# A change to a kernel

A Trainium2 kernel in Tile. Each change is traced through the code before it is run; then its result is given, and at the end why.

## The inputs

From the reference program:

~~~python
D_MODEL = 1024
BATCH = 1
SEQ = 2048
DEPTH = 2
GRID_W = 64
CTX_LEN = 256
D_CHUNK = D_MODEL // 4
D_ATTN = D_MODEL // 2
D_LRU = D_MODEL // 4
D_MIX = D_CHUNK + D_ATTN + D_LRU
CHUNK = 128
A_GROUPS = 4
A_GDIM = D_CHUNK // A_GROUPS
HEAD_DIM = 64
N_HEADS = D_ATTN // HEAD_DIM
N_KV_HEADS = N_HEADS // 4
GQA_GROUP = N_HEADS // N_KV_HEADS
D_KV = N_KV_HEADS * HEAD_DIM
Q_BLOCK = 128
ROPE_THETA = 10000.0
LRU_BLOCKS = 4
LRU_BDIM = D_LRU // LRU_BLOCKS
CONV_W = 4
LRU_C = 8.0
N_DIR = 2
IN_SPLITS = (D_CHUNK, D_CHUNK, D_CHUNK,
             D_ATTN, D_KV, D_KV, D_ATTN,
             D_LRU, D_LRU)
IN_OFFSETS = tuple(int(s) for s in np.cumsum(IN_SPLITS)[:-1])
D_IN = int(sum(IN_SPLITS))
ALPHA = (2.0 * DEPTH) ** 0.25
BETA = (8.0 * DEPTH) ** -0.25
LN_EPS = 1e-6
RMS_EPS = 1e-6
kernel_name = "hybrid_parallel_groups_dit_block"
_first_inputs = setup_inputs
_narrow_inputs = setup_inputs
~~~

The reference program's inputs, by name, type and shape:

~~~text
x: float32 [1, 2048, 1024]
c: float32 [1, 1024]
ctx: float32 [1, 256, 1024]
c_ctx: float32 [1024]
w_ada: float32 [2, 1024, 3072]
b_ada: float32 [2, 3072]
w_in: float32 [2, 1024, 2560]
a_norm_g: float32 [2, 256]
a_norm_b: float32 [2, 256]
a_ws: float32 [2, 4, 128, 128]
a_bs: float32 [2, 4, 128]
q_norm_g: float32 [2, 64]
k_norm_g: float32 [2, 64]
conv_w: float32 [2, 4, 256]
conv_b: float32 [2, 256]
lru_wr: float32 [2, 2, 4, 64, 64]
lru_br: float32 [2, 2, 256]
lru_wi: float32 [2, 2, 4, 64, 64]
lru_bi: float32 [2, 2, 256]
lru_lam: float32 [2, 2, 256]
w_o: float32 [2, 1024, 1024]
ln_g: float32 [2, 1024]
ln_b: float32 [2, 1024]
~~~

## The kernel

This version passes the check below. Parts that the changes do not touch are left out, as marked.

~~~python
import math
from contextlib import ExitStack
import concourse.bass as bass
import concourse.tile as tile
from concourse import mybir
from concourse._compat import with_exitstack
F32 = mybir.dt.float32
F16 = mybir.dt.float16
BF16 = mybir.dt.bfloat16
I32 = mybir.dt.int32
AF = mybir.ActivationFunctionType
OP = mybir.AluOpType
AX = mybir.AxisListType.X
PSUM = bass.MemoryType.PSUM
DRAM = bass.MemoryType.DRAM
D = 1024
KC = 8
SEQ = 2048
CTX = 256
TB = 256
NB = 1 + SEQ // TB
# ... lines 22 to 27 left out
def rows_bcast(src, n, parts=128):
    return bass.AP(tensor=src.tensor, offset=src.offset, ap=[[0, parts], [1, n]])
@with_exitstack
def tile_hybrid_groups(
    ctx: ExitStack, tc: tile.TileContext,
    x, c, ctxt, c_ctx, w_ada, b_ada, w_in, a_norm_g, a_norm_b, a_ws, a_bs,
    q_norm_g, k_norm_g, conv_w, conv_b, lru_wr, lru_br, lru_wi, lru_bi, lru_lam,
    w_o, ln_g, ln_b, rope, out,
):
    nc = tc.nc
    DEPTH = w_in.shape[0]
    V, S, G, T = nc.vector, nc.scalar, nc.gpsimd, nc.tensor
# ... lines 40 to 53 stand in the diff
    x1_d = dr.tile([SEQ, D], F32, name="x1_d")
    c1_d = dr.tile([CTX, D], F32, name="c1_d")
    KK = cst.tile([128, 2, NKT, 128], F16, name="KK")
# ... lines 57 to 101 stand in the diff
        wh = pool.tile([128, KC, w], F16, name=f"wh_{g}")
        wl = pool.tile([128, KC, w], F16, name=f"wl_{g}")
        Wt[l][g] = (wh, wl)
        for k in range(KC):
            wf = stage()
            nc.sync.dma_start(wf, w_in[l, k * 128:(k + 1) * 128, c0:c0 + w])
            if k % 2:
                S.activation(wh[:, k], wf, AF.Copy, scale=WS)
            else:
                G.tensor_scalar(wh[:, k], wf, WS, 1.0, op0=OP.mult, op1=OP.mult)
            V.scalar_tensor_tensor(wl[:, k], wf, WS, wh[:, k], op0=OP.mult, op1=OP.subtract)
            yield
    Wt = [{} for _ in range(DEPTH)]
    def pump(gens, n):
        while n and gens:
            try:
                next(gens[0])
                n -= 1
            except StopIteration:
                gens.pop(0)
    def layer(l):
        last = l == DEPTH - 1
        x_src = x[0] if l == 0 else x1_d
        c_src = ctxt[0] if l == 0 else c1_d
        x_dst = out[0] if last else x1_d
# ... lines 127 to 132 stand in the diff
        lp = lctx.enter_context(tc.tile_pool(name=f"lp{l}", bufs=1))
        hbl = [None, None]
        hbc = lp.tile([128, 2], F32, name="hbc")
        def z_phase():
            st = ExitStack()
# ... lines 138 to 215 stand in the diff
                cnt[0] += 1
                return zp.tile([128, 512], F32, name="wf", tag=t, bufs=2 if t in ("gt1", "lra", "sag") else 1)
            order = ["cc", "ag", "kv", "uv", "bg"]
            def ada_gate():
                for h in range(2):
                    ps = pp.tile([2, 512], F32, name="gtp", tag="zps", bufs=4)
                    c0 = 2 * D + h * 512
                    for k in range(KC):
                        w = zp.tile([128, 512], F32, name="wga", tag="xm", bufs=2)
                        nc.sync.dma_start(w, w_ada[l, k * 128:(k + 1) * 128, c0:c0 + 512])
                        yield
                        T.matmul(ps, vcs[:, k], w, start=(k == 0), stop=(k == KC - 1))
                    bt = zp.tile([2, 512], F32, name="gbt", tag="sbg")
# ... lines 229 to 238 stand in the diff
                n = TB
                rx = rxb[b]
                xr = zp.tile([128, 2, n], F32, name="xr", tag="xr")
                for cc in range(2):
                    V.tensor_scalar(xr[:, cc], rx[:, cc, 0:n], pc[:, 12 + cc:13 + cc], pc[:, 20 + cc:21 + cc],
# ... lines 244 to 254 left out
                for d in range(2):
                    gt = []
# ... lines 257 to 273 left out
                    th = zp.tile([128, 2, n], F32, name="th", tag="th")
                    S.activation(th, r, AF.Tanh)
                    a = zp.tile([128, 2, n], F32, name="lra", tag="lra", bufs=2)
                    S.activation(a, r, AF.Exp, scale=-1.0)
                    S.activation(r, a, AF.Square)
                    V.scalar_tensor_tensor(th, r, 1.0, th, op0=OP.add, op1=OP.mult)
                    S.activation(th, th, AF.Sqrt)
                    G.tensor_tensor(ig, ig, xr, op=OP.mult)
# ... lines 282 to 288 stand in the diff
                                                 0.0 if b == 0 else hfl[cc], op0=OP.mult, op1=OP.add)
                            hfl[cc] = hc[:, cc:cc + 1]
                        V.tensor_copy(hc, h[:, :, n - 1])
                        if full(b):
# ... lines 293 to 307 left out
            xT = {}
            side = []
            def start(g):
                if next(g, 0) is None:
                    side.append(g)
# ... lines 313 to 315 left out
                        side.remove(g)
            def prep(b):
                ci = 0 if b else 1
# ... lines 319 to 339 stand in the diff
                                     scale=adaT[l][1][:, k, ci:ci + 1])
                    ks = slice(2 * k2, 2 * k2 + 2)
                    G.tensor_scalar(xh[:, ks], xm, 1.0, 1.0, op0=OP.mult, op1=OP.mult)
                    V.tensor_tensor(xl[:, ks], xm, xh[:, ks], op=OP.subtract)
                xT[b] = (xh, xl)
            def nat(xT_b, t, g, c0=0):
                xh, xl = xT_b
# ... lines 347 to 349 left out
                ts = slice(t * 128, (t + 1) * 128)
# ... lines 351 to 355 left out
            def gmlp(b, uv, sag):
# ... lines 357 to 363 left out
                for t in range(2):
                    V.tensor_scalar(uv[:, t, 256:512], uv[:, t, 256:512], mv[:, t, 0:1], rv[:, t:t + 1],
                                    op0=OP.subtract, op1=OP.mult)
# ... lines 367 to 375 stand in the diff
                    yield
                ga = pp.tile([128, 4, 2, 64], F32, name="ga", tag="zps", bufs=4)
                for g in range(4):
                    gs = slice(g * 64, (g + 1) * 64)
                    T.matmul(ga[:, g], wsh[:, g], vh[:, :, gs], start=True, stop=False)
                    T.matmul(ga[:, g], wsh[:, g], vl[:, :, gs], start=False, stop=False)
                    T.matmul(ga[:, g], wsl[:, g], vh[:, :, gs], start=False, stop=True)
                for g in range(4):
                    gs = slice(g * 64, (g + 1) * 64)
                    V.scalar_tensor_tensor(sag[:, :, gs], ga[:, g], bs[:, g:g + 1], sag[:, :, gs],
                                           op0=OP.add, op1=OP.mult)
                yield
                yield
                yt = pp.tile([128, 2, n], F32, name="yt", tag="tr", bufs=2)
# ... lines 390 to 396 stand in the diff
            def heads(b, qk, ss):
                h0 = 0 if full(b) else 8
                nh = 10 - h0
# ... lines 400 to 407 left out
                for t in range(2):
# ... lines 409 to 411 left out
                    t1 = zp.tile([128, 10, 64], F32, name="t1", tag="t1")
# ... lines 413 to 416 left out
                    else:
                        rp = zp.tile([128, 2, 64], F32, name="rp", tag="rp")
                        r0 = (b - 1) * TB + t * 128
# ... lines 420 to 425 left out
                        t2 = zp.tile([128, 10, 64], F32, name="t2", tag="t2")
# ... lines 427 to 448 left out
                for t in range(2):
                    yield
                    kt = 2 * b + t
                    ts = slice(t * 128, (t + 1) * 128)
# ... lines 453 to 464 left out
                if full(b):
                    nc.sync.dma_start(QSd[b], QS)
            def block(b, bi):
                xh, xl = xTb = xT.pop(b)
                if bi + 1 < NB:
# ... lines 470 to 476 stand in the diff
                    cs = slice(cc * 128, (cc + 1) * 128)
                    for k in range(KC):
                        T.matmul(ps, wh[:, k, cs], xh[:, k], start=(k == 0), stop=False)
                        T.matmul(ps, wh[:, k, cs], xl[:, k], start=False, stop=False)
                        T.matmul(ps, wl[:, k, cs], xh[:, k], start=False, stop=(k == KC - 1))
# ... lines 482 to 485 left out
                    if cc == 1:
                        if b <= 1:
                            V.memset(rx[:, :, 0:2], 0.0)
                        else:
                            V.tensor_copy(rx[:, :, 0:2], rxb[b - 1][:, :, n:n + 2])
# ... lines 491 to 497 stand in the diff
                    if cc % 2:
                        tick()
                if full(b):
                    nc.sync.dma_start(LRd[b][1], sg)
                qk = [zp.tile([128, 10, 64], F32, name=f"qk{t}", tag="qk", bufs=2) for t in range(2)]
                ss = zp.tile([128, 2, 10], F32, name="ss", tag="ss")
                if full(b):
                    sag = zp.tile([128, 2, 256], F32, name="sag", tag="sag", bufs=2)
# ... lines 506 to 513 left out
                for t in range(2):
                    kt = 2 * b + t
                    c0 = 0 if full(b) else 256
# ... lines 517 to 528 left out
                if full(b):
# ... lines 530 to 535 left out
                    for t in range(2):
                        sbg = zp.tile([128, 512], F32, name="sbg", tag="sbg")
                        ps = nat(xTb, t, "bg")
                        S.activation(sbg, ps, AF.Silu, scale=IW)
                        nc.sync.dma_start(SBd[b][:, t], sbg)
# ... lines 541 to 547 stand in the diff
                    block(b, bi)
                    while bi + 1 < NB and border[bi + 1] not in xT:
                        tick()
# ... lines 551 to 560 stand in the diff
                        nc.sync.dma_start(lr[:, 0:3], LRd[b][0:3, :, cc].rearrange("a p t -> p a t"))
                        hb = lr[:, 2]
                    else:
                        nc.sync.dma_start(lr, LRd[b][:, :, cc].rearrange("a p t -> p a t"))
                        hb = p.tile([128, TB], F32, name="hb", tag=f"hb{cc}", bufs=2)
                        V.tensor_tensor_scan(hb[:, ::-1], lr[:, 2, ::-1], lr[:, 3, ::-1], hbl[cc],
                                             op0=OP.mult, op1=OP.add)
# ... lines 568 to 582 stand in the diff
            def wo_prep():
                for k in range(KC):
                    wf = p.tile([128, D], F32, name="wof", tag="xw", bufs=2)
                    nc.sync.dma_start(wf, w_o[l, k * 128:(k + 1) * 128])
                    yield
                    S.activation(OH[:, k], wf, AF.Copy, scale=WS)
                    V.scalar_tensor_tensor(OL[:, k], wf, WS, OH[:, k], op0=OP.mult, op1=OP.subtract)
                    yield
# ... lines 591 to 604 left out
            blk, sbs, yas = {}, {}, {}
# ... lines 606 to 612 left out
                sb = p.tile([128, 2, 512], F32, name="asb", tag="asb", bufs=2)
                nc.sync.dma_start(sb, SBd[b])
                sbs[b] = sb
# ... lines 616 to 622 stand in the diff
                    load(b)
                QS, QB = blk[b]
                kv = h // 4
                nk = CTX + SEQ if b else CTX
                mz = MZ[u % 3]
                for t in range(2):
                    pm = p.tile([128, 5], F32, name="pm", tag="pm", bufs=4)
                    i = 0
                    for k0 in range(0, nk, 512):
                        w = min(512, nk - k0)
                        ps = pp.tile([128, 512], F32, name="sps", tag="sps", bufs=3)
# ... lines 634 to 637 left out
                        if i < 5 or t == 0:
                            yield
                    V.tensor_reduce(mz[:, t, 64:65], pm[:, :i], axis=AX, op=OP.max, negate=True)
                for _ in range(5):
                    yield
                mp = pp.tile([65, TB], F32, name="mp", tag="sps", bufs=3)
# ... lines 644 to 696 stand in the diff
                b, h = units[u]
                QS, QB = blk[b]
                kv = h // 4
# ... lines 700 to 714 left out
            def attend(u, j):
# ... lines 716 to 722 left out
                for i in range(2):
                    kt = 2 * j + i
                    for t in range(2):
                        ts = slice(t * 128, (t + 1) * 128)
# ... lines 727 to 744 left out
                for t in range(2):
                    hs = slice(h * 64, (h + 1) * 64)
                    V.scalar_tensor_tensor(yB[:, t, hs], ol[:, t], rc[:, t:t + 1], sb[:, t, hs],
                                           op0=OP.mult, op1=OP.mult)
                if h == 7:
                    wos.append(wo(b))
            def wo(b):
# ... lines 752 to 764 stand in the diff
                            T.transpose(ps[:, i, t * 128:(t + 1) * 128], yB[:, t, cc * 128:(cc + 1) * 128], idF)
                    cs = slice(2 * c2, 2 * c2 + 2)
                    S.activation(yt[:, 0, cs], ps, AF.Copy, scale=ysc(b))
                    V.scalar_tensor_tensor(yt[:, 1, cs], ps, ysc(b), yt[:, 0, cs], op0=OP.mult, op1=OP.subtract)
                    yield
                    yield
                def chunk(hl, k, ts):
                    if k < 2:
# ... lines 773 to 779 stand in the diff
                    nc.scalar.dma_start(xt, src[ts])
                    r = p.tile([128, D], F32, name="r", tag="r", bufs=2)
# ... lines 782 to 788 stand in the diff
                            T.matmul(ps, chunk(1, k, ts), OH[:, k, ns], start=False, stop=(k == 5))
                            if k != 5:
                                yield
                        V.tensor_tensor(r[:, ns], ps, gB[:, ci, ns], op=OP.mult)
                        V.scalar_tensor_tensor(r[:, ns], xt[:, ns], ALPHA, r[:, ns], op0=OP.mult, op1=OP.add)
# ... lines 794 to 801 left out
                    V.tensor_scalar(nm, mv[:, 0:1], rv, -1.0, op0=OP.mult, op1=OP.mult)
                    S.activation(r, r, AF.Identity, bias=nm, scale=rv)
                    G.tensor_tensor(r, r, lng, op=OP.mult)
                    G.tensor_tensor(r, r, lnb, op=OP.add)
# ... lines 806 to 811 stand in the diff
            mx = [maxp(u) for u in range(len(units))]
            def upto(u):
                while len(units) - len(mx) <= u and mx:
                    try:
                        next(mx[0])
                    except StopIteration:
                        mx.pop(0)
            fill = []
# ... lines 820 to 826 stand in the diff
                        yield
                rights.close()
                for a in prep:
                    yield
# ... lines 831 to 837 stand in the diff
                                                                        tag="xw", bufs=2)):
# ... lines 839 to 844 stand in the diff
                for s in range(len(steps) + LAG):
                    if s < len(steps):
# ... lines 847 to 850 left out
                        if len(units) - len(mx) < u + LOOK:
                            due += 16.0 / 9
                            n = int(due)
                            due -= n
                            pump(mx, n)
# ... lines 856 to 872 stand in the diff
_INS = ['x', 'c', 'ctx', 'c_ctx', 'w_ada', 'b_ada', 'w_in', 'a_norm_g', 'a_norm_b', 'a_ws', 'a_bs',
        'q_norm_g', 'k_norm_g', 'conv_w', 'conv_b', 'lru_wr', 'lru_br', 'lru_wi', 'lru_bi', 'lru_lam',
        'w_o', 'ln_g', 'ln_b']
_OUTS = [((1, 2048, 1024), 'float32')]
def rope_table(n=SEQ, grid_w=64, theta=10000.0, nf=16):
# ... lines 878 to 881 left out
    for half, idx in enumerate((pos // grid_w, pos % grid_w)):
        ang = idx.astype(np.float32)[:, None] * inv
# ... lines 884 to 887 left out
def kernel(**inputs):
# ... lines 889 to 895 left out
    for name in _INS + ["rope"]:
        a = rope_table() if name == "rope" else _np.ascontiguousarray(inputs[name])
        arrays[f"in_{name}_dram"] = a
        args.append(nc.dram_tensor(f"in_{name}_dram", a.shape, _mybir.dt.from_np(a.dtype), kind="ExternalInput").ap())
    for i, (shape, dtype) in enumerate(_OUTS):
        dt = _mybir.dt.from_np(_np.dtype(dtype))
        args.append(nc.dram_tensor(f"out_{i}_dram", shape, dt, kind="ExternalOutput").ap())
# ... lines 903 to 906 left out
~~~

## The check

Each version is built for the chip and then run in the instruction-level simulator with its race detector on. The run must end, and the outputs must be finite and agree with the reference within bounds. A version can fail by a data race, a semaphore race, a deadlock, NaN or inf, wrong values, a read of memory that it has not written, or a refusal by the build. The simulator fills memory that was never written with NaN and refuses most reads of bytes that still belong to an earlier tile. Tile gives a tile its slot at its first write; tiles of one tag take their slots in the order in which the code first writes them, while other ready work may be reordered; a deadlock over slots is found when the kernel is built.

## Change 1, to the kernel above

~~~diff
--- before.py
+++ after.py
@@ -40,14 +40,8 @@
     cst = ctx.enter_context(tc.tile_pool(name="cst", bufs=1))
     dr = ctx.enter_context(tc.tile_pool(name="dr", bufs=1, space=DRAM))
     idF = cst.tile([128, 128], F32, name="idF")
-    with tc.tile_pool(name="io", bufs=1) as p:
-        iot = p.tile([128, 128], I32, name="iot")
-        G.iota(iot, pattern=[[1, 128]], base=0, channel_multiplier=-1)
-        V.tensor_scalar(idF, iot, 0.0, None, op0=OP.is_equal)
     idH = cst.tile([128, 128], F16, name="idH")
-    V.tensor_copy(idH, idF)
     nhalf = cst.tile([128, 32], F32, name="nhalf")
-    V.memset(nhalf, -0.5)
     vcs = cst.tile([128, KC, 2], F32, name="vcs")
     adaT = [[cst.tile([128, KC, 2], F32, name=f"adaT{l}{j}") for j in range(2)] for l in range(DEPTH)]
     gate_d = [dr.tile([2, D], F32, name=f"gate_d{l}") for l in range(DEPTH)]
@@ -57,45 +51,53 @@
     KB = cst.tile([65, 2, NKT, 128], F16, name="KB")
     VX = cst.tile([128, NKT, 2, 130], F16, name="VX")
     MZ = [cst.tile([128, 2, 65], F16, name=f"MZ{i}") for i in range(3)]
-    V.memset(KB[64:65], 1.0)
-    V.memset(VX[:, :, :, 128:129], 1.0)
-    for m in MZ:
-        V.memset(m, 0.0)
     def rsq(pool, dst, src, scale, eps, n):
         t = pool.tile([128, n], F32, name="rsq_t", tag=f"rsq{n}", bufs=2)
         G.tensor_scalar(t, src, scale, eps, op0=OP.mult, op1=OP.add)
         G.tensor_tensor(dst, t, nhalf[:, :n], op=OP.pow)
-    with tc.tile_pool(name="c0", bufs=1) as p, tc.tile_pool(name="c0p", bufs=1, space=PSUM) as pp:
-        craw = p.tile([16, 128], F32, name="craw")
-        nc.sync.dma_start(craw[0:8], c.rearrange("o (k p) -> (o k) p", p=128))
-        nc.sync.dma_start(craw[8:16], c_ctx.rearrange("(k p) -> k p", p=128))
-        S.activation(craw, craw, AF.Silu)
-        cps = pp.tile([128, 2, KC], F32, name="cps")
-        T.transpose(cps.rearrange("p i k -> p (i k)"), craw, idF[:16, :16])
-        V.tensor_copy(vcs, cps.rearrange("p i k -> p k i"))
-    def ada(l, js):
-        with tc.tile_pool(name=f"ada{l}_{js[0]}", bufs=1, reuse_waits="tile") as p, \
-                tc.tile_pool(name=f"adap{l}_{js[0]}", bufs=1, space=PSUM, reuse_waits="tile") as pp:
-            for j in js:
-                acc = pp.tile([2, 2, 512], F32, name="acc", tag="acc", bufs=2)
+    def consts_late():
+        V.memset(nhalf, -0.5)
+        V.tensor_copy(idH, idF)
+        V.memset(VX[:, :, :, 128:129], 1.0)
+        for m in MZ:
+            V.memset(m, 0.0)
+        G.memset(KB[64:65], 1.0)
+    def ada_start():
+        with tc.tile_pool(name="c0", bufs=1) as p, tc.tile_pool(name="c0p", bufs=1, space=PSUM) as pp:
+            craw = p.tile([16, 128], F32, name="craw")
+            nc.scalar.dma_start(craw[0:8], c.rearrange("o (k p) -> (o k) p", p=128))
+            nc.scalar.dma_start(craw[8:16], c_ctx.rearrange("(k p) -> k p", p=128))
+            ws = []
+            for j in range(2):
                 for k in range(KC):
-                    w = p.tile([128, 2, 512], F32, name="wada", tag="wada", bufs=4)
-                    nc.sync.dma_start(w, w_ada[l, k * 128:(k + 1) * 128, j * D:(j + 1) * D]
+                    w = p.tile([128, 2, 512], F32, name=f"wada{j}{k}")
+                    nc.sync.dma_start(w, w_ada[0, k * 128:(k + 1) * 128, j * D:(j + 1) * D]
                                       .rearrange("p (a b) -> p a b", b=512))
+                    ws.append(w)
+            bts = []
+            for j in range(2):
+                bt = p.tile([2, D], F32, name=f"bt{j}")
+                nc.scalar.dma_start(bt, rows_bcast(b_ada[0, j * D:(j + 1) * D], D, 2))
+                bts.append(bt)
+            iot = p.tile([128, 128], I32, name="iot")
+            G.iota(iot, pattern=[[1, 128]], base=0, channel_multiplier=-1)
+            V.tensor_scalar(idF, iot, 0.0, None, op0=OP.is_equal)
+            S.activation(craw, craw, AF.Silu)
+            cps = pp.tile([128, 2, KC], F32, name="cps")
+            T.transpose(cps.rearrange("p i k -> p (i k)"), craw, idF[:16, :16])
+            V.tensor_copy(vcs, cps.rearrange("p i k -> p k i"))
+            for j in range(2):
+                acc = pp.tile([2, 2, 512], F32, name=f"acc{j}")
+                for k in range(KC):
                     for n in range(2):
-                        T.matmul(acc[:, n], vcs[:, k], w[:, n], start=(k == 0), stop=(k == KC - 1))
-                bt = p.tile([2, D], F32, name="bt", tag="bt", bufs=2)
-                nc.scalar.dma_start(bt, rows_bcast(b_ada[l, j * D:(j + 1) * D], D, 2))
-                row = p.tile([2, D], F32, name="row", tag="row", bufs=2)
-                V.scalar_tensor_tensor(row, acc.rearrange("p a b -> p (a b)"), 1.0 if j == 1 else 0.0,
-                                       bt, op0=OP.add, op1=OP.add)
-                if j == 2:
-                    nc.sync.dma_start(gate_d[l], row)
-                else:
-                    tp = pp.tile([128, KC, 2], F32, name="tp", tag="tp", bufs=2)
-                    for k in range(KC):
-                        T.transpose(tp[:, k], row[:, k * 128:(k + 1) * 128], idF[:2, :2])
-                    V.tensor_copy(adaT[l][j], tp)
+                        T.matmul(acc[:, n], vcs[:, k], ws[j * KC + k][:, n], start=(k == 0), stop=(k == KC - 1))
+                row = p.tile([2, D], F32, name=f"row{j}")
+                V.scalar_tensor_tensor(row, acc.rearrange("p a b -> p (a b)"), float(j), bts[j],
+                                       op0=OP.add, op1=OP.add)
+                tp = pp.tile([128, KC, 2], F32, name=f"tp{j}")
+                for k in range(KC):
+                    T.transpose(tp[:, k], row[:, k * 128:(k + 1) * 128], idF[:2, :2])
+                V.tensor_copy(adaT[0][j], tp)
     GRP = {"uv": (0, 512), "ag": (512, 512), "kv": (1024, 512), "bg": (1536, 512), "cc": (2048, 512)}
     def load_w(l, g, pool, stage):
         c0, w = GRP[g]
@@ -127,6 +129,7 @@
         QSd = [dr.tile([128, 8, TB], F16, name=f"QSd{l}_{b}") for b in range(NB)]
         SBd = [dr.tile([128, 2, 512], F32, name=f"SBd{l}_{b}") for b in range(NB)]
         YAd = [dr.tile([128, 2, 2, TB], F16, name=f"YAd{l}_{b}") for b in range(NB)]
+        YCd = [dr.tile([128, 2, 2, TB], F16, name=f"YCd{l}_{b}") for b in range(NB)]
         LRd = [dr.tile([4, 128, 2, TB], F32, name=f"LRd{l}_{b}") for b in range(NB)]
         full = lambda b: b > 0 or not last
         ysc = lambda b: 2.0 ** -4 if b else 2.0 ** -8
@@ -138,78 +141,7 @@
             wp = st.enter_context(tc.tile_pool(name=f"zw{l}", bufs=1, reuse_waits="tile"))
             zp = st.enter_context(tc.tile_pool(name=f"zp{l}", bufs=1, reuse_waits="tile"))
             pp = st.enter_context(tc.tile_pool(name=f"zps{l}", bufs=1, space=PSUM, reuse_waits="tile"))
-            prow = wp.tile([22, 128], F32, name="prow")
-            nc.scalar.dma_start(prow[0:4], lru_lam[l].rearrange("d (a p) -> (d a) p", p=128))
-            nc.scalar.dma_start(prow[4:8], lru_br[l].rearrange("d (a p) -> (d a) p", p=128))
-            nc.scalar.dma_start(prow[8:12], lru_bi[l].rearrange("d (a p) -> (d a) p", p=128))
-            nc.scalar.dma_start(prow[12:20], conv_w[l].rearrange("d (a p) -> (d a) p", p=128))
-            nc.scalar.dma_start(prow[20:22], conv_b[l].rearrange("(a p) -> a p", p=128))
-            tps = pp.tile([128, 512], F32, name="tps", tag="tr", bufs=2)
-            T.transpose(tps[:, 0:22], prow, idF[:22, :22])
-            pc = wp.tile([128, 22], F32, name="pc")
-            V.tensor_copy(pc, tps[:, 0:22])
-            sp = wp.tile([128, 4], F32, name="sp")
-            t0 = wp.tile([128, 4], F32, name="t0")
-            t1 = wp.tile([128, 4], F32, name="t1")
-            t2 = wp.tile([128, 4], F32, name="t2")
-            t3 = wp.tile([128, 4], F32, name="t3")
-            S.activation(t0, pc[:, 0:4], AF.Abs)
-            S.activation(t0, t0, AF.Exp, scale=-1.0)
-            V.tensor_scalar(t1, t0, 2.0, None, op0=OP.add)
-            V.reciprocal(t1, t1)
-            V.tensor_tensor(t1, t1, t0, op=OP.mult)
-            V.tensor_tensor(t2, t1, t1, op=OP.mult)
-            V.memset(t3, 1.0 / 17)
-            for i in range(7, -1, -1):
-                V.tensor_tensor(t3, t3, t2, op=OP.mult)
-                V.tensor_scalar(t3, t3, 1.0 / (2 * i + 1), None, op0=OP.add)
-            V.tensor_tensor(t3, t3, t1, op=OP.mult)
-            V.tensor_scalar(t3, t3, 2.0, None, op0=OP.mult)
-            V.tensor_scalar(t0, pc[:, 0:4], -1.0, 0.0, op0=OP.mult, op1=OP.max)
-            V.tensor_tensor(t3, t3, t0, op=OP.add)
-            V.tensor_scalar(sp, t3, 8.0, None, op0=OP.mult)
-            lwf = zp.tile([128, 2, 2, 2, 128], F32, name="lwf", tag="xn", bufs=2)
-            V.memset(lwf, 0.0)
-            for gi, src in enumerate((lru_wr, lru_wi)):
-                for d in range(2):
-                    for hb in range(2):
-                        nc.scalar.dma_start(
-                            lwf[hb * 64:(hb + 1) * 64, d, gi, :, hb * 64:(hb + 1) * 64],
-                            src[l, d].rearrange("(a h) i j -> h i a j", h=2)[hb])
-            lwh = wp.tile([128, 2, 2, 2, 128], F16, name="lwh")
-            V.tensor_copy(lwh, lwf)
-            lwl = wp.tile([128, 2, 2, 2, 128], F16, name="lwl")
-            V.tensor_tensor(lwl, lwf, lwh, op=OP.subtract)
-            wsf = zp.tile([128, 4, 128], F32, name="wsf", tag="xm", bufs=2)
-            nc.scalar.dma_start(wsf, a_ws[l].rearrange("g p q -> p g q"))
-            wsp = pp.tile([128, 512], F32, name="wsp", tag="tr", bufs=2)
-            for g in range(4):
-                T.transpose(wsp[:, g * 128:(g + 1) * 128], wsf[:, g], idF)
-            wsh = wp.tile([128, 4, 128], F16, name="wsh")
-            V.tensor_copy(wsh.rearrange("p g q -> p (g q)"), wsp)
-            wsl = wp.tile([128, 4, 128], F16, name="wsl")
-            V.tensor_tensor(wsl.rearrange("p g q -> p (g q)"), wsp, wsh.rearrange("p g q -> p (g q)"),
-                            op=OP.subtract)
-            bsr = wp.tile([4, 128], F32, name="bsr")
-            nc.scalar.dma_start(bsr, a_bs[l])
-            bsp = pp.tile([128, 512], F32, name="bsp", tag="tr", bufs=2)
-            T.transpose(bsp[:, 0:4], bsr, idF[:4, :4])
-            bs = wp.tile([128, 4], F32, name="bs")
-            V.tensor_copy(bs, bsp[:, 0:4])
-            ang = wp.tile([128, 256], F32, name="ang")
-            nc.scalar.dma_start(ang, rows_bcast(a_norm_g[l], 256))
-            anb = wp.tile([128, 256], F32, name="anb")
-            nc.scalar.dma_start(anb, rows_bcast(a_norm_b[l], 256))
-            gqk = wp.tile([128, 2, 64], F32, name="gqk")
-            nc.scalar.dma_start(gqk[:, 0], rows_bcast(q_norm_g[l], 64))
-            nc.scalar.dma_start(gqk[:, 1], rows_bcast(k_norm_g[l], 64))
-            V.tensor_scalar(gqk[:, 0], gqk[:, 0], 0.125, None, op0=OP.mult)
-            gsw = wp.tile([128, 2, 2, 2, 16], F32, name="gsw")
-            gq5 = gqk.rearrange("p a (h s f) -> p a h s f", h=2, s=2)
-            for a in range(2):
-                for s in range(2):
-                    V.tensor_copy(gsw[:, a, :, s], gq5[:, a, :, 1 - s])
-            stg = ["gt0", "gt1", "lra", "th", "xr", "hf", "sag", "sg", "sbg"]
+            stg = ["gt0", "gt1", "lra", "th", "xr", "sag", "sbg"]
             cnt = [0]
             def stage():
                 t = stg[cnt[0] % len(stg)]
@@ -229,10 +161,79 @@
                     nc.sync.dma_start(bt, rows_bcast(b_ada[l, c0:c0 + 512], 512, 2))
                     V.tensor_tensor(bt, bt, ps, op=OP.add)
                     nc.sync.dma_start(gate_d[l][:, h * 512:(h + 1) * 512], bt)
-            for i, g in enumerate(order):
-                if g not in Wt[l]:
-                    pump([load_w(l, g, wp, stage)], 100)
             W = Wt[l]
+            pc = sp = lwh = lwl = wsh = wsl = bs = ang = anb = gqk = gsw = None
+            def setup():
+                nonlocal pc, sp, lwh, lwl, wsh, wsl, bs, ang, anb, gqk, gsw
+                prow = zp.tile([26, 128], F32, name="prow", tag="xm", bufs=2)
+                nc.scalar.dma_start(prow[0:4], lru_lam[l].rearrange("d (a p) -> (d a) p", p=128))
+                nc.scalar.dma_start(prow[4:8], lru_br[l].rearrange("d (a p) -> (d a) p", p=128))
+                nc.scalar.dma_start(prow[8:12], lru_bi[l].rearrange("d (a p) -> (d a) p", p=128))
+                nc.scalar.dma_start(prow[12:20], conv_w[l].rearrange("d (a p) -> (d a) p", p=128))
+                nc.scalar.dma_start(prow[20:22], conv_b[l].rearrange("(a p) -> a p", p=128))
+                nc.scalar.dma_start(prow[22:26], a_bs[l])
+                gqk = wp.tile([128, 2, 64], F32, name="gqk")
+                nc.scalar.dma_start(gqk[:, 0], rows_bcast(q_norm_g[l], 64))
+                nc.scalar.dma_start(gqk[:, 1], rows_bcast(k_norm_g[l], 64))
+                ang = wp.tile([128, 256], F32, name="ang")
+                nc.scalar.dma_start(ang, rows_bcast(a_norm_g[l], 256))
+                anb = wp.tile([128, 256], F32, name="anb")
+                nc.scalar.dma_start(anb, rows_bcast(a_norm_b[l], 256))
+                lwh = wp.tile([128, 2, 2, 2, 128], F16, name="lwh")
+                lwl = wp.tile([128, 2, 2, 2, 128], F16, name="lwl")
+                for d in range(2):
+                    lwf = zp.tile([128, 2, 2, 128], F32, name="lwf", tag="xm", bufs=2)
+                    V.memset(lwf, 0.0)
+                    for gi, src in enumerate((lru_wr, lru_wi)):
+                        for hb in range(2):
+                            nc.scalar.dma_start(
+                                lwf[hb * 64:(hb + 1) * 64, gi, :, hb * 64:(hb + 1) * 64],
+                                src[l, d].rearrange("(a h) i j -> h i a j", h=2)[hb])
+                    V.tensor_copy(lwh[:, d], lwf)
+                    V.tensor_tensor(lwl[:, d], lwf, lwh[:, d], op=OP.subtract)
+                wsf = zp.tile([128, 4, 128], F32, name="wsf", tag="xm", bufs=2)
+                nc.scalar.dma_start(wsf, a_ws[l].rearrange("g p q -> p g q"))
+                yield
+                tps = pp.tile([128, 512], F32, name="tps", tag="tr", bufs=2)
+                T.transpose(tps[:, 0:26], prow, idF[:26, :26])
+                pc = wp.tile([128, 26], F32, name="pc")
+                V.tensor_copy(pc, tps[:, 0:26])
+                bs = pc[:, 22:26]
+                V.tensor_scalar(gqk[:, 0], gqk[:, 0], 0.125, None, op0=OP.mult)
+                gsw = wp.tile([128, 2, 2, 2, 16], F32, name="gsw")
+                gq5 = gqk.rearrange("p a (h s f) -> p a h s f", h=2, s=2)
+                for a in range(2):
+                    for s in range(2):
+                        V.tensor_copy(gsw[:, a, :, s], gq5[:, a, :, 1 - s])
+                sp = wp.tile([128, 4], F32, name="sp")
+                t0 = wp.tile([128, 4], F32, name="t0")
+                t1 = wp.tile([128, 4], F32, name="t1")
+                t2 = wp.tile([128, 4], F32, name="t2")
+                t3 = wp.tile([128, 4], F32, name="t3")
+                S.activation(t0, pc[:, 0:4], AF.Abs)
+                S.activation(t0, t0, AF.Exp, scale=-1.0)
+                V.tensor_scalar(t1, t0, 2.0, None, op0=OP.add)
+                V.reciprocal(t1, t1)
+                V.tensor_tensor(t1, t1, t0, op=OP.mult)
+                V.tensor_tensor(t2, t1, t1, op=OP.mult)
+                V.memset(t3, 1.0 / 17)
+                for i in range(7, -1, -1):
+                    V.tensor_tensor(t3, t3, t2, op=OP.mult)
+                    V.tensor_scalar(t3, t3, 1.0 / (2 * i + 1), None, op0=OP.add)
+                V.tensor_tensor(t3, t3, t1, op=OP.mult)
+                V.tensor_scalar(t3, t3, 2.0, None, op0=OP.mult)
+                V.tensor_scalar(t0, pc[:, 0:4], -1.0, 0.0, op0=OP.mult, op1=OP.max)
+                V.tensor_tensor(t3, t3, t0, op=OP.add)
+                V.tensor_scalar(sp, t3, 8.0, None, op0=OP.mult)
+                yield
+                wsp = pp.tile([128, 512], F32, name="wsp", tag="tr", bufs=2)
+                for g in range(4):
+                    T.transpose(wsp[:, g * 128:(g + 1) * 128], wsf[:, g], idF)
+                wsh = wp.tile([128, 4, 128], F16, name="wsh")
+                V.tensor_copy(wsh.rearrange("p g q -> p (g q)"), wsp)
+                wsl = wp.tile([128, 4, 128], F16, name="wsl")
+                V.tensor_tensor(wsl.rearrange("p g q -> p (g q)"), wsp, wsh.rearrange("p g q -> p (g q)"),
+                                op=OP.subtract)
             rxb = [None] * NB
             hfl = [None, None]
             def lru(b):
@@ -282,7 +283,7 @@
                     bx = ig
                     V.tensor_tensor(bx, th, ig, op=OP.mult)
                     if d == 0:
-                        h = zp.tile([128, 2, n], F32, name="hf", tag="hf")
+                        h = r
                         hc = zp.tile([128, 2], F32, name="hc", tag="hc", bufs=2)
                         for cc in range(2):
                             V.tensor_tensor_scan(h[:, cc], a[:, cc], bx[:, cc],
@@ -319,21 +320,25 @@
                 src = x_src[(b - 1) * TB:b * TB] if b else c_src
                 xh = zp.tile([128, KC, n], F16, name="xh", tag="xh", bufs=2)
                 xl = zp.tile([128, KC, n], F16, name="xl", tag="xl", bufs=2)
-                xn = []
-                for t in range(2):
-                    xt = zp.tile([128, D], F32, name="xn", tag="xn", bufs=2)
-                    nc.sync.dma_start(xt, src[t * 128:(t + 1) * 128])
-                    xn.append(xt)
+                xn = {}
+                def xload(h):
+                    for t in range(2):
+                        xt = zp.tile([128, 512], F32, name="xn", tag="xn", bufs=3)
+                        nc.sync.dma_start(xt, src[t * 128:(t + 1) * 128, h * 512:(h + 1) * 512])
+                        xn[t, h] = xt
+                xload(0)
                 yield
                 yield
                 for k2 in range(KC // 2):
                     yield
+                    if k2 == 1:
+                        xload(1)
                     tr = pp.tile([128, 2, n], F32, name="tr", tag="tr", bufs=2)
                     xm = zp.tile([128, 2, n], F32, name="xm", tag="xm", bufs=2)
                     for i in range(2):
                         k = 2 * k2 + i
                         for t in range(2):
-                            T.transpose(tr[:, i, t * 128:(t + 1) * 128], xn[t][:, k * 128:(k + 1) * 128], idF)
+                            T.transpose(tr[:, i, t * 128:(t + 1) * 128], xn[t, k // 4][:, k % 4 * 128:(k % 4 + 1) * 128], idF)
                     for i in range(2):
                         k = 2 * k2 + i
                         S.activation(xm[:, i], tr[:, i], AF.Identity, bias=adaT[l][0][:, k, ci:ci + 1],
@@ -367,9 +372,9 @@
                 vv = uv[:, :, 256:512]
                 G.tensor_tensor(vv, vv, ang[:, None, :].to_broadcast([128, 2, 256]), op=OP.mult)
                 G.tensor_tensor(vv, vv, anb[:, None, :].to_broadcast([128, 2, 256]), op=OP.add)
-                vh = zp.tile([128, 2, 256], F16, name="vh", tag="vh")
+                vhl = zp.tile([128, 2, 2, 256], F16, name="vhl", tag="vhl")
+                vh, vl = vhl[:, 0], vhl[:, 1]
                 G.tensor_scalar(vh, vv, 1.0, 1.0, op0=OP.mult, op1=OP.mult)
-                vl = zp.tile([128, 2, 256], F16, name="vl", tag="vl")
                 V.tensor_tensor(vl, vv, vh, op=OP.subtract)
                 G.tensor_tensor(sag, sag, uv[:, :, 0:256], op=OP.mult)
                 for _ in range(3):
@@ -390,7 +395,7 @@
                 for cc in range(2):
                     for t in range(2):
                         T.transpose(yt[:, cc, t * 128:(t + 1) * 128], sag[:, t, cc * 128:(cc + 1) * 128], idF)
-                ya = zp.tile([128, 2, 2, n], F16, name="ya", tag="ya")
+                ya = zp.tile([128, 2, 2, n], F16, name="ya", tag="vhl")
                 S.activation(ya[:, 0], yt, AF.Copy, scale=ysc(b))
                 V.scalar_tensor_tensor(ya[:, 1], yt, ysc(b), ya[:, 0], op0=OP.mult, op1=OP.subtract)
                 nc.sync.dma_start(YAd[b], ya)
@@ -470,7 +475,7 @@
                     start(prep(border[bi + 1]))
                 rx = zp.tile([128, 2, n + 3], F32, name="rx", tag="rx", bufs=2)
                 rxb[b] = rx
-                sg = zp.tile([128, 2, n], F32, name="sg", tag="sg")
+                sg = zp.tile([128, 2, n], F32, name="sg", tag="sbg")
                 wh, wl = W["cc"]
                 for cc in range(4 if full(b) else 2):
                     ps = pp.tile([128, n], F32, name="cps", tag="zc", bufs=2)
@@ -491,7 +496,7 @@
                             V.tensor_copy(rxb[b - 1][:, :, n + 2:n + 3], rx[:, :, 2:3])
                         if b == 0 or b == NB - 1:
                             V.memset(rx[:, :, n + 2:n + 3], 0.0)
-                        if bi == 1 - full(0):
+                        if bi == 1:
                             start(lru(0))
                         if b >= 2:
                             start(lru(b - 1))
@@ -541,7 +546,14 @@
                         tick()
             border = list(range(NB)) if full(0) else [1, 0] + list(range(2, NB))
             with tc.manual_schedule(engines={nc.tensor.engine}):
-                pump([prep(border[0])], 100)
+                if border[0] in xpre:
+                    xT[border[0]] = xpre.pop(border[0])
+                else:
+                    pump([prep(border[0])], 100)
+                for g in order:
+                    if g not in Wt[l]:
+                        pump([load_w(l, g, wp, stage)], 100)
+                start(setup())
                 for bi, b in enumerate(border):
                     if l == 0 and bi == 1:
                         start(ada_gate())
@@ -551,10 +563,9 @@
                 while side:
                     tick()
             st.close()
-        def lru_back(p, YC):
+        def lru_back(p):
             order = ([0] if full(0) else []) + list(range(NB - 1, 0, -1))
             for b in order:
-                bs_ = slice(b * TB, (b + 1) * TB)
                 for cc in range(2):
                     lr = p.tile([128, 4, TB], F32, name="lr", tag="lr", bufs=2)
                     if b == 0:
@@ -568,15 +579,15 @@
                         hbl[cc] = hb[:, 0:1]
                     G.tensor_tensor(lr[:, 0], lr[:, 0], hb, op=OP.add)
                     G.tensor_tensor(lr[:, 0], lr[:, 0], lr[:, 1], op=OP.mult)
-                    S.activation(YC[:, 0, cc, bs_], lr[:, 0], AF.Copy, scale=ysc(b))
-                    V.scalar_tensor_tensor(YC[:, 1, cc, bs_], lr[:, 0], ysc(b), YC[:, 0, cc, bs_],
-                                           op0=OP.mult, op1=OP.subtract)
+                    yc = p.tile([128, 2, TB], F16, name="yc", tag="yc", bufs=2)
+                    S.activation(yc[:, 0], lr[:, 0], AF.Copy, scale=ysc(b))
+                    V.scalar_tensor_tensor(yc[:, 1], lr[:, 0], ysc(b), yc[:, 0], op0=OP.mult, op1=OP.subtract)
+                    nc.sync.dma_start(YCd[b][:, :, cc], yc)
                     yield
         def att_phase():
             st = ExitStack()
             p = st.enter_context(tc.tile_pool(name=f"ap{l}", bufs=1, reuse_waits="tile"))
             wp = st.enter_context(tc.tile_pool(name=f"aw{l}", bufs=1, reuse_waits="tile"))
-            YC = wp.tile([128, 2, 2, CTX + SEQ], F16, name="YC")
             pp = st.enter_context(tc.tile_pool(name=f"aps{l}", bufs=1, space=PSUM, reuse_waits="tile"))
             OH = wp.tile([128, KC, D], F16, name="OH")
             OL = wp.tile([128, KC, D], F16, name="OL")
@@ -616,7 +627,9 @@
             def load_ya(b):
                 ya = p.tile([128, 2, 2, TB], F16, name="aya", tag="aya", bufs=2)
                 nc.sync.dma_start(ya, YAd[b])
-                yas[b] = ya
+                yc = p.tile([128, 2, 2, TB], F16, name="ayc", tag="ayc", bufs=2)
+                nc.sync.dma_start(yc, YCd[b])
+                yas[b] = (ya, yc)
             def maxp(u):
                 b, h = units[u]
                 if h == 0:
@@ -644,53 +657,53 @@
                 for t in range(2):
                     T.matmul(mp[:, t * 128:(t + 1) * 128], mz[:, t], idH, start=True, stop=True)
                 S.copy(QB[64:65, h], mp[64:65])
-            def ada_dve(l2):
-                one = p.tile([128, 1], F32, name="one", tag="one")
-                V.memset(one, 1.0)
+            def ada_pe(l2):
                 for j in (1, 0, 2):
-                    nci = 1 if (j == 2 and l2 == DEPTH - 1) else 2
-                    gt = p.tile([128, 2, KC], F32, name="agt", tag="agt")
                     for h in range(2):
                         c0 = j * D + h * 512
-                        acc = p.tile([128, 2, 512], F32, name="acc", tag="acc")
+                        acc = pp.tile([2, 512], F32, name="acc", tag="mm", bufs=1)
+                        brow = p.tile([128, 512], F32, name="brow", tag="brow")[0:2]
+                        nc.sync.dma_start(brow, rows_bcast(b_ada[l2, c0:c0 + 512], 512, 2))
                         for k in range(KC):
-                            w = p.tile([128, 512], F32, name="wad", tag="xw", bufs=2)
+                            w = p.tile([128, 512], F32, name="wad", tag="wad", bufs=3)
                             nc.sync.dma_start(w, w_ada[l2, k * 128:(k + 1) * 128, c0:c0 + 512])
                             yield
-                            for i in range(nci):
-                                if k == 0:
-                                    V.tensor_scalar(acc[:, i], w, vcs[:, k, i:i + 1], None, op0=OP.mult)
-                                else:
-                                    V.scalar_tensor_tensor(acc[:, i], w, vcs[:, k, i:i + 1], acc[:, i],
-                                                           op0=OP.mult, op1=OP.add)
-                                yield
-                        brow = p.tile([1, 512], F32, name="brow", tag="brow")
-                        nc.sync.dma_start(brow, rows_bcast(b_ada[l2, c0:c0 + 512], 512, 1))
-                        for _ in range(5):
-                            yield
-                        tp = pp.tile([128, 2, 4], F32, name="atp", tag="sps", bufs=3)
-                        for i in range(nci):
-                            for k in range(4):
-                                ks = slice(k * 128, (k + 1) * 128)
-                                T.matmul(tp[:, i, k:k + 1], acc[:, i, ks], one, start=True, stop=False)
-                                T.matmul(tp[:, i, k:k + 1], brow[:, ks], one[0:1], start=False, stop=True)
-                        hs = slice(4 * h, 4 * h + 4)
-                        if j < 2:
-                            V.tensor_scalar(adaT[l2][j][:, hs], tp.rearrange("p i k -> p k i"), float(j), None,
-                                            op0=OP.add)
-                        else:
-                            V.tensor_copy(gt[:, 0:nci, hs], tp[:, 0:nci])
-                        yield
-                    if j < 2:
-                        continue
+                            T.matmul(acc, vcs[:, k], w, start=(k == 0), stop=(k == KC - 1))
+                        V.scalar_tensor_tensor(brow, acc, float(j == 1), brow, op0=OP.add, op1=OP.add)
+                        if j == 2:
+                            nc.sync.dma_start(gate_d[l2][:, h * 512:(h + 1) * 512], brow)
+                            continue
+                        yield
+                        yield
+                        tp = pp.tile([128, 4, 2], F32, name="atp", tag="sps", bufs=3)
+                        for k in range(4):
+                            T.transpose(tp[:, k], brow[:, k * 128:(k + 1) * 128], idF[:2, :2])
+                        V.tensor_copy(adaT[l2][j][:, 4 * h:4 * h + 4], tp)
+            def prep_ahead(l2, b, pool):
+                xh = pool.tile([128, KC, TB], F16, name="xhp")
+                xl = pool.tile([128, KC, TB], F16, name="xlp")
+                for t in range(2):
+                    ts = slice(t * 128, (t + 1) * 128)
+                    xt = p.tile([128, D], F32, name="pxn", tag="pxn")
+                    r0 = (b - 1) * TB + t * 128
+                    nc.sync.dma_start(xt, x1_d[r0:r0 + 128])
                     for _ in range(4):
                         yield
-                    gp = pp.tile([16, 128], F32, name="agp", tag="sps", bufs=3)
-                    T.transpose(gp[0:8 * nci], gt[:, 0:nci].rearrange("p i k -> p (i k)"), idF)
-                    gs = p.tile([16, 128], F32, name="ags", tag="ags")
-                    V.tensor_copy(gs[0:8 * nci], gp[0:8 * nci])
-                    nc.sync.dma_start(gate_d[l2][0:nci].rearrange("i (k q) -> (i k) q", q=128), gs[0:8 * nci])
-                    yield
+                    for q in range(2):
+                        tr = pp.tile([128, 4, 128], F32, name="ptr", tag="sps", bufs=3)
+                        xm = p.tile([128, 4, 128], F32, name="pxm", tag="pxm")
+                        for i in range(4):
+                            k = 4 * q + i
+                            T.transpose(tr[:, i], xt[:, k * 128:(k + 1) * 128], idF)
+                        for i in range(4):
+                            k = 4 * q + i
+                            S.activation(xm[:, i], tr[:, i], AF.Identity, bias=adaT[l2][0][:, k, 0:1],
+                                         scale=adaT[l2][1][:, k, 0:1])
+                        ks = slice(4 * q, 4 * q + 4)
+                        G.tensor_scalar(xh[:, ks, ts], xm, 1.0, 1.0, op0=OP.mult, op1=OP.mult)
+                        V.tensor_tensor(xl[:, ks, ts], xm, xh[:, ks, ts], op=OP.subtract)
+                        yield
+                xpre[b] = (xh, xl)
             yBs = {}
             pvs, pls = {}, {}
             def scores(u, j):
@@ -752,13 +765,18 @@
                 yB = yBs.pop(b)
                 blk.pop(b)
                 sbs.pop(b)
-                ya = yas.pop(b)
+                ya, yc = yas.pop(b)
                 ci = 0 if b else 1
                 src = x_src[(b - 1) * TB:b * TB] if b else c_src
                 dst = x_dst[(b - 1) * TB:b * TB] if b else c1_d
                 yt = p.tile([128, 2, 4, TB], F16, name="yt", tag="yt", bufs=1)
+                def ptile(shape, name):
+                    if not tail[0]:
+                        return pp.tile(shape, F32, name=name, tag="mm", bufs=1)
+                    tail[0] += 1
+                    return pp.tile(shape, F32, name=name, tag="sps", bufs=3)
                 for c2 in range(2):
-                    ps = pp.tile([128, 2, TB], F32, name="ytp", tag="mm", bufs=1)
+                    ps = ptile([128, 2, TB], "ytp")
                     for i in range(2):
                         for t in range(2):
                             cc = 2 * c2 + i
@@ -773,7 +791,7 @@
                         return ya[:, hl, k, ts]
                     if k < 6:
                         return yt[:, hl, k - 2, ts]
-                    return YC[:, hl, k - 6, b * TB + ts.start:b * TB + ts.stop]
+                    return yc[:, hl, k - 6, ts]
                 for t in range(2):
                     ts = slice(t * 128, (t + 1) * 128)
                     xt = p.tile([128, D], F32, name="xt", tag="xw", bufs=2)
@@ -782,7 +800,7 @@
                     st6 = p.tile([128, 2, 6], F32, name="st6", tag="st6", bufs=2)
                     for nh in range(2):
                         ns = slice(nh * 512, (nh + 1) * 512)
-                        ps = pp.tile([128, 512], F32, name="wops", tag="mm", bufs=1)
+                        ps = ptile([128, 512], "wops")
                         for k in (0, 1, 6, 7, 2, 3, 4, 5):
                             T.matmul(ps, chunk(0, k, ts), OH[:, k, ns], start=(k == 0), stop=False)
                             T.matmul(ps, chunk(0, k, ts), OL[:, k, ns], start=False, stop=False)
@@ -806,6 +824,7 @@
                     nc.scalar.dma_start(dst[ts], r)
                     yield
             wos = []
+            tail = [0]
             LAG = 3
             LOOK = 2
             steps = [(u, j) for u, (b, h) in enumerate(units) for j in range(NKT // 2 if b else 1)]
@@ -820,7 +839,7 @@
             rights = ExitStack()
             lrp = rights.enter_context(tc.tile_pool(name=f"lr{l}", bufs=1, side="right", reuse_waits="tile"))
             def fill_main():
-                back, prep = lru_back(lrp, YC), wo_prep()
+                back, prep = lru_back(lrp), wo_prep()
                 for a in back:
                     yield
                     if next(prep, None) is None:
@@ -831,7 +850,9 @@
                 if not last:
                     wpool = wst.enter_context(tc.tile_pool(name=f"wpre{l}", bufs=1, side="right",
                                                            reuse_waits="tile"))
-                    for a in ada_dve(l + 1):
+                    while adas:
+                        yield
+                    for a in prep_ahead(l + 1, 1, wpool):
                         yield
                     for g in PRE:
                         for a in load_w(l + 1, g, wpool, lambda: p.tile([128, 512], F32, name="wfp",
@@ -839,6 +860,7 @@
                             yield
                             yield
             fill = [fill_main()]
+            adas = [] if last else [ada_pe(l + 1)]
             with tc.manual_schedule(engines={nc.tensor.engine}):
                 upto(1)
                 due = 0.0
@@ -856,17 +878,24 @@
                     if s >= LAG:
                         attend(*steps[s - LAG])
                     pump(wos, 1)
-                    if s % 3 or s < 60:
+                    pump(adas, 1)
+                    if s == 70:
+                        pump(adas, 1000)
+                    if s < 60 or (s > 120 and s % 3):
                         pump(fill, 1)
                 pump(fill, 1000)
+                tail[0] = 1
                 pump(wos, 1000)
             st.close()
         z_phase()
         wst.close()
         att_phase()
     PRE = ("cc", "ag")
+    xpre = {}
     wst = ExitStack()
-    ada(0, (0, 1))
+    with tc.manual_schedule(engines={nc.tensor.engine, nc.sync.engine, nc.scalar.engine}):
+        ada_start()
+    consts_late()
     for l in range(DEPTH):
         with ExitStack() as lctx:
             layer(l)
~~~

### Trace

1. The hunks, in order.
   - Head: `idF`, `nhalf`, `KB`, `VX` and `MZ` initialisation moves into `ada_start` and `consts_late`. `ada` becomes `ada_start` with 16 separate `wada` tiles, `acc0/1` and `tp0/1`.
   - Layer: new DRAM tiles `YCd`.
   - z_phase: parameters move into the generator `setup` (tags `xm`, `tr`), and `a_bs` joins `prow` as rows 22 to 25. `stage` loses `hf` and `sg`.
   - lru: `h = r`.
   - prep: `xn` becomes four [128,512] tiles over `bufs=3`.
   - gmlp: `vh`/`vl` become one tile `vhl`, whose tag `ya` shares.
   - block: `sg` takes tag `sbg`, and lru(0) starts at `bi == 1`.
   - border: `xpre` may supply the first xT, and weights load after prep.
   - lru_back: stores `yc` to `YCd`; `load_ya` reads it.
   - att: `ada_dve` becomes `ada_pe` (tags `mm`, `sps`, `wad`, `brow`), and `prep_ahead` reads `x1_d`. wo uses `ptile`.
   - Schedule: `adas`, the flush at s == 70, and new fill gating.

2. Head. `vcs` needs `cps`, which needs `craw` after Silu and `idF`. The iota and the compare that write `idF` precede the transpose in the code. The 16 weight tiles take 16 x 4 KiB = 64 KiB per partition; `bt0/1` and `row0/1` add 16 KiB. PSUM takes `cps` 1 bank, `acc0/1` 2 banks each and `tp0/1` 1 each: 7 of 8. Each `acc[:, n]` is 512 fp32, one bank, so the two open groups have separate zero regions. `G.memset(KB[64:65], 1.0)` is an SBUF write and legal on GpSimd. The first `rsq` use of `nhalf` comes after `consts_late`. Closed.

3. `setup` on tag `xm`, two slots. `prow` holds one; `lwf` d=0 takes the other, is released after `V.tensor_tensor(lwl[:, 0], ...)`, then d=1, then `wsf`. Could `prow` block them for ever? Its transpose needs only its DMAs and an idle `tr`, and stands in the tensor order before anything that needs `wsf`. No cycle. Who writes `pc` before lru? `start(setup())` runs to its first yield; block 0 ticks after cc=1 (writes `pc`, `gsw`, `sp`) and after cc=3 (writes `wsh`, `wsl`). lru(0) starts only at bi=1. `bs = pc[:, 22:26]` matches `prow[22:26]`, and both `prow` and `pc` cover 26. Closed.

4. prep. `xload(0)` takes slots 0 and 1. At k2=1, `xload(1)` takes slot 2 and its second tile waits for a slot. The release comes from the k2=1 transposes, where k=2,3 gives `k // 4 == 0`, so they read only the first pair. Nothing on the tensor queue ahead of them needs the waiting tile. k2=2 gives k=4,5, so half 1, columns 0 and 128; k2=3 ends at column 512. The indices are right.

5. Tag `vhl`. `ya` is written after the `ga` matmuls have read `vh` and `vl`; both tiles are 2 KiB. Tag `sbg`: `sg` is first written after the cc=1 tick, and cc=3 is on the tensor queue before the next tick. A `gbt` load made in that tick waits for the `sg` store, which is free to go first because only the tensor engine is manual there. `h = r`: `r`'s last visible read as a gate value is the `th` product, before the scan. Closed on the printed lines.

6. YCd. `lru_back` writes `YCd[b][:, :, cc]`, [128,2,256], from `yc`. `load_ya(b)` reads it; its call site is left out. The same value formerly sat in `YC` and was needed at wo(b). Fill has run lru_back to its end by about s=36 (step 8). The `load_ya` of block 0 cannot be placed from the printed lines; nothing rests on it here.

7. The new read in `prep_ahead`: `nc.sync.dma_start(xt, x1_d[r0:r0 + 128])` with b=1, so r0=0 for t=0. Who writes x1_d rows 0 to 127, and when is that traced? The writer is `nc.scalar.dma_start(dst[ts], r)` in wo(1), layer 0, where `dst = x_dst[0:256]` and `x_dst` is `x1_d`. wo(1) is appended by attend when `h == 7`. `kt = 2 * b + t` reaches 17 and keys are CTX + SEQ = 2304 = 18 x 128, so `NKT // 2` is 9. Block 1 has 8 heads x 9 = 72 steps. Even if block 1 came first, its last step is s=71 and attend lags by LAG = 3, so wo(1) appears at s=74. With block 0's eight steps first it is s=82.

8. When does fill reach the read? `lru_back` yields per cc: 9 blocks x 2 = 18. For each, `fill_main` yields once, and again because `next(prep, None)` is None either way: 36 yields, at s=0 to 35. `wo_prep` shows 16 yields, all used up by the 18 nexts. At s=36 `rights.close()` runs, `wpool` opens and `while adas: yield` begins.

9. When does `adas` empty? `ada_pe` yields 8 times for each (j,h): 48, plus 2 for each of the four halves with j < 2: 8, so 56 in all. `pump(adas, 1)` uses s=0 to 55; at s=56 the 57th next ends it and the generator is popped. `pump(fill, 1)` follows in the same trip, s < 60 holds, `while adas` is false, and `prep_ahead` issues the x1_d load of rows 0 to 127. It yields at s=56, 57, 58 and 59, and is then paused until s > 120.

10. Could the pause or the flush save it? The pause from 60 to 120 would cover wo(1), but the t=0 load is traced four trips earlier. The `s == 70` flush finds `adas` empty. Dependencies follow code order: a read traced before the write becomes write-after-read, so the later store waits for the load instead. Lines 591 to 604 are left out; more yields of `wo_prep` there would have to number at least 42 in all to carry fill to 60, against 16 printed. The t=1 load comes after s=120 and is ordered after its write.

11. Is x1_d written by anything earlier? It is `dr.tile([SEQ, D])`; layer 0 reads `x[0]`, and only wo stores to it. So rows 0 to 127 are unwritten when loaded. The consumer is `xT[border[0]] = xpre.pop(1)` in layer 1, through the transposes and `adaT`, so the value would also spread to the output.

12. The rest. `ada_pe`: `acc` [2,512] fills one `mm` bank and is held over about 8 steps. wo's `ptile` uses the same tag with one buffer, but at s < 57 only wo(0) can exist. Its tile would be first written while `acc` still awaits matmuls later on the manually ordered tensor queue; that could be a slot cycle if wo(0) is pumped inside an open group. Block 0's order is in the left-out unit list, so this stays possible, not shown. `brow` is a [128,512] tile cut to 2 partitions, legal for both DMA and V.

13. Weighing. The early x1_d load follows from printed counts on every schedule; the `mm` overlap hangs on an unseen unit order. The forecast is that the run is stopped by a read of DRAM rows never written, with NaN in the output as its other face.

Verdict before the run: it reads memory that it has not written, or goes out of bounds (chance of passing: 12 in 100).

### Result

The version produced NaN or inf.

~~~text
NonfiniteError: x1_d_70 has 131072 nan elements, 100%
~~~

## Trying a fix

Steps 7 to 11 found it: `x1_d_70` is `x1_d`, and 131072 is the 128 x 1024 elements of the first load in `prep_ahead`. A repair must hold that generator until `wo(1)` has traced both stores; a flag set by `wo` needs no step counts.

~~~diff
--- before.py
+++ after.py
@@ -824,4 +824,6 @@
                     nc.scalar.dma_start(dst[ts], r)
                     yield
+                x1_done.add(b)
+            x1_done = set()
             wos = []
             tail = [0]
@@ -851,5 +853,5 @@
                     wpool = wst.enter_context(tc.tile_pool(name=f"wpre{l}", bufs=1, side="right",
                                                            reuse_waits="tile"))
-                    while adas:
+                    while adas or 1 not in x1_done:
                         yield
                     for a in prep_ahead(l + 1, 1, wpool):
~~~

Both loads of `x1_d` are now traced after both stores of `wo(1)`, so each waits for written rows. If block 1 comes first, `wo(1)` appears at s=74, and its roughly 34 printed yields likely end it before fill resumes at s=121; several hundred steps remain for 12 + 32 yields. The left-out call of `load_ya` could still precede a `YCd` store, and values of layer 1 were never reached. Passing is likelier than not. Chance of passing: 82 in 100.

The patched version passed the check.

The pass confirms that the load of `x1_d` was the only fault the check meets and that no `YCd` read came too early; it shows nothing of a chip, where the patched version was not run. The patch cures the fault and, where `wo(1)` ends before fill resumes at s=121, gives up the first load's place ahead of the pause. Whether it ends by then rests on the left-out unit list.

## Why change 1 failed

A read depends only on writes traced before it; one traced after makes the store wait for the load instead. That rule comes from Tile's order of dependencies, which follows the code. Before the change, layer 1 read `x1_d` only in its own phases, which are traced after `att_phase` of layer 0 has ended.

A chip would be harmed too: the code has the load take whatever bytes `x1_d` held before, and they feed block 1 of layer 1. Not run.

The trace in hindsight. Steps 7 to 11 hold and decide the case. Step 13 expected the run to be "stopped by a read of DRAM rows never written"; the message reports NaN found in `x1_d` itself, where step 13 had named NaN in the output as the other face. The order of `units`, any further yields of `wo_prep` and the call site of `load_ya` lie in left-out lines. The `mm` doubt of step 12 touches lines that the patched version leaves as they were; it builds and runs, so no slot deadlock occurs there. Step 3 names block 0, which comes first only in layer 0; layer 1 begins with block 1.

To carry over. When a change moves a read of a tile to a place that is traced earlier, check that the write it needs is still traced before it. Where both stand in generators, count the yields of both under the pump gates, or hold the read by a flag that the writer sets.
